# A change to a kernel

A Trainium2 kernel in Tile. Each change is traced through the code before it is run; then its result is given, and at the end why.

## The inputs

From the reference program:

~~~python
D_MODEL = 1024
BATCH = 1
SEQ = 1024
DEPTH = 1
D_MIX = D_MODEL
MLA_HEADS = 4
MLA_NOPE = 128
MLA_ROPE = 64
MLA_V = 128
MLA_WIDTH = MLA_HEADS * MLA_V
Q_LORA = 256
KV_LORA = 128
ROPE_THETA = 10000.0
Q_BLOCK = 128
RW_HEAD = 64
RW_WIDTH = D_MIX - MLA_WIDTH
RW_HEADS = RW_WIDTH // RW_HEAD
W_LORA = 64
A_LORA = 64
RW_GN_EPS = 64e-5
NORM_EPS = 1e-6
MLA_COLS = Q_LORA + KV_LORA + MLA_ROPE
RW_SHIFT_COLS = 3 * RW_WIDTH + W_LORA + A_LORA
GATE_COLS = D_MIX
D_IN = MLA_COLS + RW_SHIFT_COLS + GATE_COLS
kernel_name = 'hymba_mla_rwkv7_sandwich'
_first_inputs = setup_inputs
_narrow_inputs = setup_inputs
~~~

The reference program's inputs, by name, type and shape:

~~~text
x: float32 [1, 1024, 1024]
positions: int32 [1, 1024]
norm_pre_g: float32 [1, 1024]
w_in: float32 [1, 1024, 3136]
mla_q_norm_g: float32 [1, 256]
mla_w_uq: float32 [1, 256, 768]
mla_kv_norm_g: float32 [1, 128]
mla_w_ukv: float32 [1, 128, 1024]
rw_mu: float32 [1, 1664]
rw_w0: float32 [1, 512]
rw_w2: float32 [1, 64, 512]
rw_a0: float32 [1, 512]
rw_a2: float32 [1, 64, 512]
rw_k_k: float32 [1, 512]
rw_k_a: float32 [1, 512]
rw_r_k: float32 [1, 8, 64]
rw_ln_g: float32 [1, 512]
rw_ln_b: float32 [1, 512]
w_out: float32 [1, 1024, 1024]
norm_post_g: float32 [1, 1024]
~~~

## The kernel

This version passes the check below.

~~~python
import math
import concourse.bass as bass
import concourse.tile as tile
from concourse import mybir
F32 = mybir.dt.float32
F32R = mybir.dt.float32r
BF16 = mybir.dt.bfloat16
I32 = mybir.dt.int32
AF = mybir.ActivationFunctionType
ALU = mybir.AluOpType
AX = mybir.AxisListType
PSUM = bass.MemoryType.PSUM
DRAM = bass.MemoryType.DRAM
T = 1024
D = 1024
HALF = 512
CH = 64
NCH = HALF // CH
CO_R, CO_K, CO_V, CO_X, CO_Z = 448, 960, 1472, 1984, 2112
EPS = 1e-6
GN_EPS = 64e-5
LAM = math.exp(-0.5)
SCALE = 192 ** -0.5
V_MU_R, V_MU_K, V_MU_V, V_MU_X = 0, 4, 8, 12
V_W0, V_A0, V_KK, V_KA, V_RK, V_LG, V_LB = 13, 17, 21, 25, 29, 33, 37
V_PRE, V_QG, V_KVG = 41, 49, 51
NV = 52
C_ID, C_MA, C_CA, C_BO, C_CE, C_SC, C_IF = 0, 128, 256, 384, 512, 640, 1160
NC_ = 1192
TWO_PI_PARTS = (6.28125, 0.001934051513671875, 1.2552365660667419e-06, 1.5893254712295857e-08)
def hymba_layer(tc, x, pos, w_in, w_out, w_uq, w_ukv, vecs, w2, a2, consts, post_g, out, dbg=None):
    nc = tc.nc
    V, S, G, PE, SP = nc.vector, nc.scalar, nc.gpsimd, nc.tensor, nc.sync
    uid = [0]
    def alloc(pool, shape, tag, dt=F32, bufs=None):
        uid[0] += 1
        kw = {} if bufs is None else {"bufs": bufs}
        return pool.tile(list(shape), dt, tag=tag, name=f"{tag}_{uid[0]}", **kw)
    def bc(ap, shape):
        return ap.to_broadcast(list(shape))
    with tc.tile_pool(name="cst", bufs=1) as cp, \
            tc.tile_pool(name="dr", bufs=1, space=DRAM) as dp:
        cst = alloc(cp, (128, NC_), "cst")
        vec = alloc(cp, (128, NV), "vec")
        SP.dma_start(cst, consts)
        SP.dma_start(vec, vecs)
        ident = cst[:, C_ID:C_ID + 128]
        maskA = cst[:, C_MA:C_MA + 128]
        causal = cst[:, C_CA:C_CA + 128]
        bones = cst[:, C_BO:C_BO + 128]
        center = cst[:, C_CE:C_CE + 128]
        scmask = cst[:, C_SC:C_SC + 520]
        invf = cst[:, C_IF:C_IF + 32]
        epst = alloc(cp, (128, 2), "epst")
        V.memset(epst[:, 0:1], EPS)
        V.memset(epst[:, 1:2], GN_EPS)
        omm = alloc(cp, (128, 13), "omm")
        V.tensor_scalar(omm, vec[:, 0:13], -1.0, 1.0, ALU.mult, ALU.add)
        oka = alloc(cp, (128, 4), "oka")
        V.tensor_scalar(oka, vec[:, V_KA:V_KA + 4], -1.0, 1.0, ALU.mult, ALU.add)
        nkk = alloc(cp, (128, 4), "nkk")
        V.tensor_scalar(nkk, vec[:, V_KK:V_KK + 4], -1.0, 0.0, ALU.mult, ALU.add)
        plast = alloc(cp, (128, 13), "plast")
        V.memset(plast, 0.0)
        Sst = alloc(cp, (128, 4, 64), "Sst")
        V.memset(Sst, 0.0)
        zs = alloc(dp, (D, T), "zs")
        yrw = alloc(dp, (HALF, T), "yrw")
        cTd = alloc(dp, (2, 128, 3, HALF), "cTd")
        krd = alloc(dp, (2, 128, 4, 64), "krd")
        phase1(tc, locals())
        phase2(tc, locals())
        if dbg:
            for k_, v_ in dbg.items():
                SP.dma_start(v_, locals()[k_])
def phase1(tc, E):
    nc = tc.nc
    V, S, G, PE, SP = nc.vector, nc.scalar, nc.gpsimd, nc.tensor, nc.sync
    alloc, bc = E["alloc"], E["bc"]
    vec, omm, oka, nkk, plast, Sst = (E[k] for k in ("vec", "omm", "oka", "nkk", "plast", "Sst"))
    ident, maskA, bones, center, scmask = (E[k] for k in ("ident", "maskA", "bones", "center", "scmask"))
    epst, x, w_in, w2, a2 = (E[k] for k in ("epst", "x", "w_in", "w2", "a2"))
    zs, yrw, cTd, krd, dp = (E[k] for k in ("zs", "yrw", "cTd", "krd", "dp"))
    with tc.tile_pool(name="p1", bufs=1) as P1, \
            tc.tile_pool(name="p1ps", bufs=2, space=PSUM) as PP:
        def pj(shape=(128, 512)):
            return alloc(PP, shape, "pj", bufs=4)
        def wk(shape=(128, 512)):
            return alloc(PP, shape, "wk", bufs=2)
        def chp(shape=(128, 512)):
            return alloc(PP, shape, "ch", bufs=2)
        def col(c):
            return vec[:, c:c + 1]
        lora = {}
        for nm, src in (("w", w2), ("a", a2)):
            wf = alloc(P1, (128, 512), "wf", bufs=3)
            SP.dma_start(wf[0:64], src)
            SP.dma_start(wf[64:128], src)
            wh = alloc(P1, (128, 512), f"l{nm}h", F32R)
            wl = alloc(P1, (128, 512), f"l{nm}l", F32R)
            G.tensor_scalar(wh, wf, 1.0, 1.0, ALU.mult, ALU.mult)
            G.tensor_tensor(wl, wf, wh.bitcast(F32), ALU.subtract)
            lora[nm] = (wh, wl)
        def stage_a(h):
            uH = alloc(P1, (128, 8, HALF), "uH", F32R)
            uL = alloc(P1, (128, 8, HALF), "uL", F32R)
            for pr in range(2):
                xs = []
                for q in range(2):
                    t = h * 4 + pr * 2 + q
                    xt = alloc(P1, (128, D), "wf", bufs=3)
                    SP.dma_start(xt, x[t * 128:(t + 1) * 128, :])
                    junk = alloc(P1, (128, D), "junk", BF16)
                    ss = alloc(P1, (128, 1), "ss1", bufs=4)
                    S.activation(junk, xt, AF.Square, accum_out=ss)
                    sd = alloc(P1, (128, 1), "sd1", bufs=4)
                    S.activation(sd, ss, AF.Sqrt, bias=epst[:, 0:1], scale=1.0 / D)
                    rs = alloc(P1, (128, 1), "rs1", bufs=4)
                    V.reciprocal(rs, sd)
                    V.tensor_scalar_mul(xt, xt, rs)
                    xs.append(xt)
                for k2 in range(4):
                    ps = wk((128, 2, 256))
                    for kk in range(2):
                        kb = k2 * 2 + kk
                        for q in range(2):
                            PE.transpose(ps[:, kk, q * 128:(q + 1) * 128], xs[q][:, kb * 128:(kb + 1) * 128], ident)
                    for kk in range(2):
                        kb = k2 * 2 + kk
                        sl = slice(pr * 256, pr * 256 + 256)
                        S.activation(uH[:, kb, sl], ps[:, kk], AF.Copy, scale=col(V_PRE + kb))
                        V.scalar_tensor_tensor(uL[:, kb, sl], ps[:, kk], col(V_PRE + kb),
                                               uH[:, kb, sl].bitcast(F32), ALU.mult, ALU.subtract)
            return uH, uL
        def load_w(src, shape):
            wf = alloc(P1, shape, "wf", bufs=3)
            SP.dma_start(wf, src)
            wh = alloc(P1, shape, "wh", F32R, bufs=2)
            wl = alloc(P1, shape, "wl", F32R, bufs=2)
            G.tensor_scalar(wh, wf, 1.0, 1.0, ALU.mult, ALU.mult)
            G.tensor_tensor(wl, wf, wh.bitcast(F32), ALU.subtract)
            return wh, wl
        def proj(u, c0):
            uH, uL = u
            wh, wl = load_w(w_in[:, c0:c0 + 128].rearrange("(k p) n -> p k n", p=128), (128, 8, 128))
            ps = pj()
            n = 0
            for kb in range(8):
                for w_, u_ in ((wh, uH), (wh, uL), (wl, uH)):
                    PE.matmul(ps, w_[:, kb], u_[:, kb], start=(n == 0), stop=(n == 23))
                    n += 1
            return ps
        def shifted(ps, vi, tag, bufs):
            q = alloc(P1, (128, 512), "q", bufs=2)
            S.activation(q, ps, AF.Copy, scale=omm[:, vi:vi + 1])
            o = alloc(P1, (128, 512), tag, bufs=bufs)
            V.scalar_tensor_tensor(o[:, 1:512], ps[:, 0:511], col(vi), q[:, 1:512], ALU.mult, ALU.add)
            V.scalar_tensor_tensor(o[:, 0:1], plast[:, vi:vi + 1], col(vi), q[:, 0:1], ALU.mult, ALU.add)
            S.copy(plast[:, vi:vi + 1], ps[:, 511:512])
            return o
        def lora_in(h, u):
            px = shifted(proj(u, CO_X), V_MU_X, "px", 1)
            th = alloc(P1, (128, 512), "th")
            S.activation(th[0:64], px[0:64], AF.Tanh)
            xw = alloc(P1, (128, 512), "xw", F32R)
            xa = alloc(P1, (128, 512), "xa", F32R)
            V.tensor_copy(xw[0:64], th[0:64])
            V.tensor_tensor(xw[64:128], th[0:64], xw[0:64].bitcast(F32), ALU.subtract)
            V.tensor_copy(xa[64:128], px[64:128])
            V.tensor_tensor(xa[0:64], px[64:128], xa[64:128].bitcast(F32), ALU.subtract)
            return xw, xa
        def lora_mm(nm, xx, cb):
            wh, wl = lora[nm]
            ps = pj()
            PE.matmul(ps, wh[:, cb * 128:(cb + 1) * 128], xx, start=True, stop=False)
            PE.matmul(ps, wl[:, cb * 128:(cb + 1) * 128], xx, start=False, stop=True)
            return ps
        def group_tiles():
            return dict(
                LS=alloc(P1, (128, NCH, 2, 2, 128), "LS"),
                SV=alloc(P1, (128, NCH, 2, 2, 64), "SV"),
                BK=alloc(P1, (128, NCH, 2, 2, 64), "BK"),
                AB=alloc(P1, (128, NCH, 2, 128), "AB"),
                Dg=alloc(P1, (128, 2, NCH), "Dg", bufs=2),
                bv=[None, None],
            )
        def prep(h, u, xx, g, cl, gt):
            cb = 2 * g + cl
            LS, SV, BK, AB, Dg = (gt[k] for k in ("LS", "SV", "BK", "AB", "Dg"))
            xw, xa = xx
            pw = lora_mm("w", xw, cb)
            sg = alloc(P1, (128, NCH, 65), "sg")
            G.memset(sg[:, :, 0:1], 0.0)
            S.activation(sg[:, :, 1:65], pw.rearrange("p (c t) -> p c t", t=64), AF.Sigmoid, bias=col(V_W0 + cb))
            pa = lora_mm("a", xa, cb)
            a = alloc(P1, (128, 512), "a")
            S.activation(a, pa, AF.Sigmoid, bias=col(V_A0 + cb))
            cs = alloc(P1, (128, NCH, 65), "cs")
            V.tensor_tensor_scan(cs.rearrange("p c t -> p (c t)"), scmask, sg.rearrange("p c t -> p (c t)"),
                                 0.0, ALU.mult, ALU.add)
            Ed = alloc(P1, (128, NCH, 65), "Ed")
            S.activation(Ed, cs, AF.Exp, scale=-LAM)
            Ei = alloc(P1, (128, NCH, 64), "Ei")
            S.activation(Ei, cs[:, :, 1:65], AF.Exp, scale=LAM)
            V.tensor_copy(Dg[:, cl], Ed[:, :, 64])
            k = shifted(proj(u, CO_K + cb * 128), V_MU_K + cb, "k", 1)
            sq = alloc(P1, (128, 512), "sq")
            S.activation(sq, k, AF.Square, scale=col(V_KK + cb))
            pss = wk((128, 512))
            for c in range(NCH):
                for e in range(2):
                    r = slice(e * 64, e * 64 + 64)
                    PE.matmul(pss[r, c:c + 1], sq[r, c * 64:(c + 1) * 64], bones[r, e * 64:e * 64 + 1],
                              start=True, stop=True)
            rn = alloc(P1, (128, NCH), "rn", bufs=2)
            V.tensor_scalar_max(rn, pss[:, 0:NCH], 1e-24)
            V.reciprocal(rn, rn)
            rs = alloc(P1, (128, NCH, 2), "rs", bufs=2)
            G.memset(rs, 1.0)
            G.tensor_copy(rs[0:64, :, 0], rn[0:64])
            G.tensor_copy(rs[64:128, :, 1], rn[64:128])
            kf = alloc(P1, (128, 512), "kf")
            G.tensor_scalar(kf, a, col(V_KA + cb), oka[:, cb:cb + 1], ALU.mult, ALU.add)
            V.tensor_tensor(kf, k, kf, ALU.mult)
            aE = a
            V.tensor_tensor(aE, a, Ei.rearrange("p c t -> p (c t)"), ALU.mult)
            pl = alloc(P1, (128, NCH, 3, 64), "pl")
            k3 = k.rearrange("p (c t) -> p c t", t=64)
            V.scalar_tensor_tensor(pl[:, :, 1], k3, nkk[:, cb:cb + 1], aE.rearrange("p (c t) -> p c t", t=64),
                                   ALU.mult, ALU.mult)
            kf3 = kf.rearrange("p (c t) -> p c t", t=64)
            V.tensor_tensor(pl[0:64, :, 2], kf3[0:64], Ei[0:64], ALU.mult)
            V.tensor_tensor(pl[64:128, :, 0], kf3[64:128], Ei[64:128], ALU.mult)
            for e in range(2):
                r = slice(e * 64, e * 64 + 64)
                V.scalar_tensor_tensor(LS[r, :, cl, e, 0:64], k3[r], vec[r, V_KK + cb:V_KK + cb + 1], Ed[r, :, 0:64],
                                       ALU.mult, ALU.mult)
            rr = shifted(proj(u, CO_R + cb * 128), V_MU_R + cb, "r", 1)
            r3 = rr.rearrange("p (c t) -> p c t", t=64)
            for e in range(2):
                r = slice(e * 64, e * 64 + 64)
                V.tensor_tensor(LS[r, :, cl, e, 64:128], r3[r], Ed[r, :, 1:65], ALU.mult)
            rk = alloc(P1, (128, 512), "sq")
            V.scalar_tensor_tensor(rk, rr, col(V_RK + cb), kf, ALU.mult, ALU.mult)
            v = shifted(proj(u, CO_V + cb * 128), V_MU_V + cb, "v", 1)
            pb = pj()
            PE.matmul(pb, bones, rk, start=True, stop=True)
            bv = alloc(P1, (128, 512), "bv", bufs=3)
            V.tensor_tensor(bv, pb, v, ALU.mult)
            gt["bv"][cl] = bv
            pv = wk((128, 4, 128))
            for w_ in range(4):
                PE.transpose(pv[:, w_], v[:, w_ * 128:(w_ + 1) * 128], ident)
            S.copy(SV[64:128, 0::2, cl, 0, :], pv[0:64, :, 0:64])
            V.tensor_copy(SV[64:128, 1::2, cl, 0, :], pv[64:128, :, 0:64])
            S.copy(SV[0:64, 0::2, cl, 1, :], pv[0:64, :, 64:128])
            V.tensor_copy(SV[0:64, 1::2, cl, 1, :], pv[64:128, :, 64:128])
            for c4 in range(0, NCH, 4):
                pX = wk((128, 4, 128))
                pY = wk((128, 4, 128))
                for ci in range(4):
                    c = c4 + ci
                    for e in range(2):
                        r = slice(e * 64, e * 64 + 64)
                        o = slice(64 - e * 64, 128 - e * 64)
                        PE.matmul(pX[r, ci], pl[r, c, 1], LS[r, c, cl, e, :], start=True, stop=True)
                        PE.matmul(pY[o, ci], pl[r, c, 2 - 2 * e], LS[r, c, cl, e, :], start=True, stop=True)
                for ci in range(4):
                    c = c4 + ci
                    V.scalar_tensor_tensor(AB[:, c, cl], pX[:, ci], rn[:, c:c + 1], maskA, ALU.mult, ALU.mult)
                for e in range(2):
                    o = slice(64 - e * 64, 128 - e * 64)
                    V.tensor_tensor(LS[o, c4:c4 + 4, cl, e, :], pY[o],
                                    bc(maskA[o].unsqueeze(1), (64, 4, 128)), ALU.mult)
            for e in range(2):
                r = slice(e * 64, e * 64 + 64)
                pB = wk((128, NCH, 64))
                for c in range(NCH):
                    PE.transpose(pB[:, c], pl[r, c, 1 - e:3 - e].rearrange("p a b -> p (a b)"), ident[r, r])
                V.tensor_tensor(BK[:, :, cl, e], pB, bc(rs[:, :, e:e + 1], (128, NCH, 64)), ALU.mult)
        TT = alloc(P1, (128, NCH, 2, 64), "TT")
        G.memset(TT, 0.0)
        def inverse(h, g, gt):
            AB = gt["AB"]
            sa = alloc(E["dp"], (2, 2, NCH, 2, 32, 32), f"sa{h}{g}")
            sx = alloc(E["dp"], (2, NCH, 2, 32, 32), f"sx{h}{g}")
            st = alloc(E["dp"], (2, 2, NCH, 2, 32, 32), f"st{h}{g}")
            for e in range(2):
                for b in range(2):
                    p0 = e * 64 + b * 32
                    SP.dma_start(sa[e, b].rearrange("c l j t -> j (c l) t"),
                                 AB[p0:p0 + 32, :, :, b * 32:b * 32 + 32].rearrange("p c l t -> p (c l) t"))
            At = alloc(P1, (64, 32, 32), "At")
            SP.dma_start(At, sa.rearrange("e b c l j t -> (e b c l) j t"))
            X = alloc(P1, (64, 32, 32), "X")
            Xf = X.rearrange("p i c -> p (i c)")
            G.memset(X, 0.0)
            G.memset(Xf[:, 0::33], 1.0)
            for j in range(31):
                n, w = 31 - j, j + 1
                tmp = alloc(P1, (64, 256), "tmp", bufs=2)
                t3 = tmp[:, 0:n * w].rearrange("p (n w) -> p n w", w=w)
                V.tensor_tensor(t3, bc(At[:, j, j + 1:32].unsqueeze(2), (64, n, w)),
                                bc(X[:, j, 0:w].unsqueeze(1), (64, n, w)), ALU.mult)
                V.tensor_tensor(X[:, j + 1:32, 0:w], X[:, j + 1:32, 0:w], t3, ALU.add)
            Xt = alloc(P1, (64, 32, 32), "Xt")
            V.tensor_copy(Xt, X.rearrange("p i c -> p c i"))
            for e in range(2):
                SP.dma_start(sx[e].rearrange("c l i j -> (c l) i j"), X[e * 32:e * 32 + 16])
            SP.dma_start(st.rearrange("e b c l j t -> (e b c l) j t"), Xt)
            X1 = alloc(P1, (128, NCH, 2, 32), "X1")
            X2T = alloc(P1, (128, NCH, 32), "X2T")
            for e in range(2):
                p0 = e * 64
                SP.dma_start(X1[p0:p0 + 32].rearrange("p c l j -> p (c l) j"), sx[e].rearrange("c l i j -> i (c l) j"))
                for b in range(2):
                    SP.dma_start(TT[p0 + b * 32:p0 + b * 32 + 32, :, :, b * 32:b * 32 + 32].rearrange("p c l t -> p (c l) t"),
                                 st[e, b].rearrange("c l j t -> j (c l) t"))
                for cl in range(2):
                    q = cl * 2 + e
                    SP.dma_start(X2T[q * 32:q * 32 + 32], st[e, 1, :, cl].rearrange("c j t -> j c t"))
            pF = chp((128, NCH, 32))
            for c in range(NCH):
                for cl in range(2):
                    for e in range(2):
                        q = cl * 2 + e
                        r = slice(e * 64, e * 64 + 32)
                        PE.matmul(pF[q * 32:q * 32 + 32, c], AB[r, c, cl, 32:64], X1[r, c, cl], start=True, stop=True)
            F = alloc(P1, (128, NCH, 32), "F")
            V.tensor_copy(F, pF)
            for cl in range(2):
                pG = chp((128, NCH, 32))
                for c in range(NCH):
                    for e in range(2):
                        q = slice((cl * 2 + e) * 32, (cl * 2 + e) * 32 + 32)
                        r = slice(e * 64, e * 64 + 32)
                        PE.matmul(pG[r, c], F[q, c], X2T[q, c], start=True, stop=True)
                V.tensor_copy(TT[0:32, :, cl, 32:64], pG[0:32])
                S.copy(TT[64:96, :, cl, 32:64], pG[64:96])
        def chain(h, g, gt):
            LS, SV, BK, AB, Dg = (gt[k] for k in ("LS", "SV", "BK", "AB", "Dg"))
            YT = alloc(P1, (128, 2, HALF), "YT")
            ev = (slice(0, 64), slice(64, 128))
            G.tensor_copy(SV[0:64, 0, :, 0, :], Sst[0:64, 2 * g:2 * g + 2])
            G.tensor_copy(SV[64:128, 0, :, 1, :], Sst[64:128, 2 * g:2 * g + 2])
            for c in range(NCH):
                pR = chp((128, 2, 64))
                for cl in range(2):
                    for e in range(2):
                        PE.matmul(pR[ev[e], cl], LS[:, c, cl, e, 0:64], SV[:, c, cl, e], start=True, stop=True)
                Rs = alloc(P1, (128, 2, 64), "Rs", bufs=2)
                V.tensor_copy(Rs, pR)
                SD = alloc(P1, (128, 2, 64), "SD", bufs=2)
                for e in range(2):
                    G.tensor_tensor(SD[ev[e]], SV[ev[e], c, :, e, :], bc(Dg[ev[e], :, c:c + 1], (64, 2, 64)), ALU.mult)
                pU = chp((128, 2, 64))
                for cl in range(2):
                    for e in range(2):
                        PE.matmul(pU[ev[e], cl], TT[ev[e], c, cl], Rs[ev[e], cl], start=True, stop=True)
                pY = chp((128, 2, 64))
                for cl in range(2):
                    for e in range(2):
                        PE.matmul(pY[ev[e], cl], SV[:, c, cl, e], LS[:, c, cl, e, 64:128], start=(cl == 0), stop=False,
                                  skip_group_check=True)
                S.copy(SV[0:64, c, :, 0, :], pU[0:64])
                V.tensor_copy(SV[64:128, c, :, 1, :], pU[64:128])
                pS = chp((128, 2, 64))
                for cl in range(2):
                    for e in range(2):
                        PE.matmul(pS[ev[e], cl], BK[:, c, cl, e], SV[:, c, cl, e], start=True, stop=True)
                for cl in range(2):
                    for e in range(2):
                        PE.matmul(pY[ev[e], cl], SV[ev[e], c, cl, e], AB[ev[e], c, cl, 64:128], start=False, stop=True,
                                  skip_group_check=True)
                for e in range(2):
                    for cl in range(2):
                        dst = SV[ev[e], c + 1, cl, e, :] if c + 1 < NCH else Sst[ev[e], 2 * g + cl]
                        V.scalar_tensor_tensor(dst, pS[ev[e], cl], Dg[ev[e], cl, c:c + 1], SD[ev[e], cl],
                                               ALU.mult, ALU.add)
                S.copy(YT[:, :, c * 64:(c + 1) * 64], pY)
            for cl in range(2):
                cb = 2 * g + cl
                pc = chp()
                PE.matmul(pc, center, YT[:, cl], start=True, stop=True)
                ysq = alloc(P1, (128, 512), "ysq")
                S.activation(ysq, pc, AF.Square)
                pvv = chp()
                PE.matmul(pvv, bones, ysq, start=True, stop=True)
                rstd = alloc(P1, (128, 512), "rstd")
                S.activation(rstd, pvv, AF.Ln, bias=epst[:, 1:2], scale=1.0 / 64)
                S.activation(rstd, rstd, AF.Exp, scale=-0.5)
                yn = alloc(P1, (128, 512), "ysq")
                V.tensor_tensor(yn, pc, rstd, ALU.mult)
                V.scalar_tensor_tensor(yn, yn, col(V_LG + cb), gt["bv"][cl], ALU.mult, ALU.add)
                SP.dma_start(yrw[cb * 128:(cb + 1) * 128, h * HALF:(h + 1) * HALF], yn)
        def mla_in(h, u):
            uH, uL = u
            pss = [pj((128, 448)) for _ in range(4)]
            for k2 in range(4):
                wh, wl = load_w(w_in[k2 * 256:(k2 + 1) * 256, 0:448].rearrange("(k p) n -> p k n", p=128), (128, 2, 448))
                for t in range(4):
                    tk = slice(t * 128, (t + 1) * 128)
                    for kk in range(2):
                        kb = k2 * 2 + kk
                        PE.matmul(pss[t], uH[:, kb, tk], wh[:, kk], start=(kb == 0), stop=False, skip_group_check=True)
                        PE.matmul(pss[t], uH[:, kb, tk], wl[:, kk], start=False, stop=False, skip_group_check=True)
                        PE.matmul(pss[t], uL[:, kb, tk], wh[:, kk], start=False, stop=(kb == 7), skip_group_check=True)
            ss = alloc(P1, (128, 2, 4), "mss")
            cq = alloc(P1, (128, 4, 384), "cq")
            kr = alloc(P1, (128, 4, 64), "kr")
            for t in range(4):
                V.tensor_copy(cq[:, t], pss[t][:, 0:384])
                S.copy(kr[:, t], pss[t][:, 384:448])
                junk = alloc(P1, (128, 1024), "junk", BF16)
                S.activation(junk[:, 0:256], cq[:, t, 0:256], AF.Square, accum_out=ss[:, 0, t:t + 1])
                S.activation(junk[:, 256:384], cq[:, t, 256:384], AF.Square, accum_out=ss[:, 1, t:t + 1])
            SP.dma_start(krd[h], kr)
            S.activation(ss[:, 0], ss[:, 0], AF.Sqrt, bias=epst[:, 0:1], scale=1.0 / 256)
            S.activation(ss[:, 1], ss[:, 1], AF.Sqrt, bias=epst[:, 0:1], scale=1.0 / 128)
            V.reciprocal(ss, ss)
            for t in range(4):
                V.tensor_scalar_mul(cq[:, t, 0:256], cq[:, t, 0:256], ss[:, 0, t:t + 1])
                V.tensor_scalar_mul(cq[:, t, 256:384], cq[:, t, 256:384], ss[:, 1, t:t + 1])
            for b in range(3):
                ps = wk()
                for t in range(4):
                    PE.transpose(ps[:, t * 128:(t + 1) * 128], cq[:, t, b * 128:(b + 1) * 128], ident)
                cT = alloc(P1, (128, 512), "cT")
                S.activation(cT, ps, AF.Copy, scale=col(V_QG + b))
                SP.dma_start(cTd[h, :, b], cT)
        def zgate(h, u):
            for b in range(8):
                ps = proj(u, CO_Z + b * 128)
                zt = alloc(P1, (128, 512), "zt", bufs=2)
                S.activation(zt, ps, AF.Silu)
                SP.dma_start(zs[b * 128:(b + 1) * 128, h * HALF:(h + 1) * HALF], zt)
        for h in range(2):
            u = stage_a(h)
            xx = lora_in(h, u)
            for g in range(2):
                gt = group_tiles()
                for cl in range(2):
                    prep(h, u, xx, g, cl, gt)
                inverse(h, g, gt)
                chain(h, g, gt)
                if g == 0:
                    mla_in(h, u)
                else:
                    zgate(h, u)
def phase2(tc, E):
    nc = tc.nc
    V, S, G, PE, SP = nc.vector, nc.scalar, nc.gpsimd, nc.tensor, nc.sync
    alloc, bc = E["alloc"], E["bc"]
    vec, epst, ident, causal, invf = (E[k] for k in ("vec", "epst", "ident", "causal", "invf"))
    x, pos, w_out, w_uq, w_ukv, post_g, out = (E[k] for k in ("x", "pos", "w_out", "w_uq", "w_ukv", "post_g", "out"))
    zs, yrw, cTd, krd = (E[k] for k in ("zs", "yrw", "cTd", "krd"))
    with tc.tile_pool(name="pw", bufs=1) as PW, \
            tc.tile_pool(name="p2ps", bufs=2, space=PSUM) as PP:
        yT = alloc(PW, (128, 4, T), "yT")
        woH = alloc(PW, (128, 8, D), "woH", F32R)
        woL = alloc(PW, (128, 8, D), "woL", F32R)
        def ps_s():
            return alloc(PP, (128, 1024), "ss", bufs=2)
        def wk(shape=(128, 512)):
            return alloc(PP, shape, "wk", bufs=2)
        def acc(shape=(128, 512)):
            return alloc(PP, shape, "acc", bufs=2)
        def split(dst_h, dst_l, src, eng_h=None, eng_l=None):
            if eng_h is S:
                S.copy(dst_h, src)
            else:
                G.tensor_scalar(dst_h, src, 1.0, 1.0, ALU.mult, ALU.mult)
            (eng_l or V).tensor_tensor(dst_l, src, dst_h.bitcast(F32), ALU.subtract)
        with tc.tile_pool(name="pa", bufs=1) as PA:
            cqH = alloc(PA, (128, 2, T), "cqH", F32R)
            cqL = alloc(PA, (128, 2, T), "cqL", F32R)
            ckH = alloc(PA, (128, T), "ckH", F32R)
            ckL = alloc(PA, (128, T), "ckL", F32R)
            uqH = alloc(PA, (128, 2, 768), "uqH", F32R)
            uqL = alloc(PA, (128, 2, 768), "uqL", F32R)
            ukH = alloc(PA, (128, 1024), "ukH", F32R)
            ukL = alloc(PA, (128, 1024), "ukL", F32R)
            krT = alloc(PA, (128, 2, T), "krT", F32R)
            qrT = alloc(PA, (128, 4, T), "qrT", F32R)
            with tc.tile_pool(name="ps", bufs=1) as P2:
                posi = alloc(P2, (128, 8), "posi", I32)
                SP.dma_start(posi, pos)
                posf = alloc(P2, (128, 8), "posf")
                V.tensor_copy(posf, posi)
                sh = (128, 8, 32)
                ang = alloc(P2, sh, "ang")
                for t in range(8):
                    V.tensor_scalar_mul(ang[:, t], invf, posf[:, t:t + 1])
                kq = alloc(P2, sh, "kq")
                MAGIC = 12582912.0
                V.tensor_scalar_mul(kq, ang, 1.0 / (2 * math.pi))
                V.tensor_scalar_add(kq, kq, MAGIC)
                V.tensor_scalar_add(kq, kq, -MAGIC)
                for part in TWO_PI_PARTS:
                    V.scalar_tensor_tensor(ang, kq, -part, ang, ALU.mult, ALU.add)
                sint = alloc(P2, sh, "sint")
                cost = alloc(P2, sh, "cost")
                def wrap(dst, src, off):
                    V.tensor_scalar_add(dst, src, off)
                    V.tensor_scalar(kq, dst, math.pi, -2 * math.pi, ALU.is_gt, ALU.mult)
                    V.tensor_tensor(dst, dst, kq, ALU.add)
                    V.tensor_scalar(kq, dst, -math.pi, 2 * math.pi, ALU.is_lt, ALU.mult)
                    V.tensor_tensor(dst, dst, kq, ALU.add)
                    V.tensor_scalar(dst, dst, 3.1415925, -3.1415925, ALU.min, ALU.max)
                    S.activation(dst, dst, AF.Sin)
                wrap(sint, ang, 0.0)
                wrap(cost, ang, math.pi / 2)
                for h in range(2):
                    ct = alloc(P2, (128, 3, HALF), "ct", bufs=1)
                    SP.dma_start(ct, cTd[h])
                    sl = slice(h * HALF, (h + 1) * HALF)
                    split(cqH[:, :, sl], cqL[:, :, sl], ct[:, 0:2], S)
                    split(ckH[:, sl], ckL[:, sl], ct[:, 2], S)
                wf = alloc(P2, (128, 2, 768), "wf", bufs=2)
                SP.dma_start(wf, w_uq.rearrange("(k p) n -> p k n", p=128))
                split(uqH, uqL, wf)
                wf = alloc(P2, (128, 1024), "wf", bufs=2)
                SP.dma_start(wf, w_ukv)
                split(ukH, ukL, wf)
                krt = alloc(P2, (128, 8, 64), "krt")
                for h in range(2):
                    SP.dma_start(krt[:, h * 4:h * 4 + 4], krd[h])
                def rope(dst, src, nh, cs, sn):
                    t1 = alloc(P2, (128, 256), "rt1")
                    t2 = alloc(P2, (128, 256), "rt2")
                    n = 1
                    for s_ in src[..., 0:32].shape[1:]:
                        n *= s_
                    shp = list(src.shape[1:-1]) + [32]
                    a1 = t1[:, 0:n].rearrange("p (a b) -> p a b", b=32)
                    a2_ = t2[:, 0:n].rearrange("p (a b) -> p a b", b=32)
                    V.tensor_tensor(a1, src[:, :, 0:32], cs, ALU.mult)
                    V.tensor_tensor(a2_, src[:, :, 32:64], sn, ALU.mult)
                    V.tensor_tensor(dst[:, :, 0:32], a1, a2_, ALU.subtract)
                    t3 = alloc(P2, (128, 256), "rt1")
                    t4 = alloc(P2, (128, 256), "rt2")
                    a3 = t3[:, 0:n].rearrange("p (a b) -> p a b", b=32)
                    a4 = t4[:, 0:n].rearrange("p (a b) -> p a b", b=32)
                    V.tensor_tensor(a3, src[:, :, 32:64], cs, ALU.mult)
                    V.tensor_tensor(a4, src[:, :, 0:32], sn, ALU.mult)
                    V.tensor_tensor(dst[:, :, 32:64], a3, a4, ALU.add)
                kro = alloc(P2, (128, 8, 64), "kro")
                rope(kro, krt, 8, cost, sint)
                kst = alloc(P2, (128, 2, 8, 2, 64), "kst")
                krr = alloc(P2, (128, 8, 64), "krr", F32R)
                S.copy(krr, kro)
                for d_ in range(2):
                    G.tensor_scalar(kst[:, 0, :, d_], krr.bitcast(F32), 1.0, 1.0, ALU.mult, ALU.mult)
                    V.tensor_tensor(kst[:, 1, :, d_], kro, krr.bitcast(F32), ALU.subtract)
                for p_ in range(2):
                    for t4 in range(2):
                        ps = wk()
                        for t in range(4):
                            PE.transpose(ps[:, t * 128:(t + 1) * 128],
                                         kst[:, p_, t4 * 4 + t].rearrange("p d c -> p (d c)"), ident)
                        S.copy(krT[:, p_, t4 * 512:(t4 + 1) * 512], ps)
                uqr_h = uqH.rearrange("p k (h c) -> p k h c", c=192)
                uqr_l = uqL.rearrange("p k (h c) -> p k h c", c=192)
                for t in range(8):
                    tk = slice(t * 128, (t + 1) * 128)
                    ps = acc((128, 4, 64))
                    n = 0
                    for kb in range(2):
                        for l_, r_ in ((cqH, uqr_h), (cqH, uqr_l), (cqL, uqr_h)):
                            PE.matmul(ps, l_[:, kb, tk], r_[:, kb, :, 128:192], start=(n == 0), stop=(n == 5))
                            n += 1
                    qo = alloc(P2, (128, 4, 64), "qo", bufs=2)
                    rope(qo, ps, 4, bc(cost[:, t].unsqueeze(1), (128, 4, 32)), bc(sint[:, t].unsqueeze(1), (128, 4, 32)))
                    qs = alloc(P2, (128, 4, 2, 64), "qs", bufs=2)
                    qrr = alloc(P2, (128, 4, 64), "qrr", F32R, bufs=2)
                    S.copy(qrr, qo)
                    G.tensor_scalar(qs[:, :, 0], qrr.bitcast(F32), 1.0, 1.0, ALU.mult, ALU.mult)
                    V.tensor_tensor(qs[:, :, 1], qo, qrr.bitcast(F32), ALU.subtract)
                    pt = wk((128, 4, 128))
                    for hd in range(4):
                        PE.transpose(pt[:, hd], qs[:, hd].rearrange("p d c -> p (d c)"), ident)
                    S.copy(qrT[:, :, tk], pt)
            with tc.tile_pool(name="ph", bufs=1) as P2:
                def head(hd):
                    qT = alloc(P2, (128, 2, T), "qT", F32R)
                    kT = alloc(P2, (128, 2, T), "kT", F32R)
                    vt = alloc(P2, (128, 2, 8, 128), "vt", F32R)
                    c0 = hd * 192
                    for t2 in range(2):
                        sl = slice(t2 * 512, (t2 + 1) * 512)
                        ps = acc()
                        n = 0
                        for kb in range(2):
                            for l_, r_ in ((uqH, cqH), (uqH, cqL), (uqL, cqH)):
                                PE.matmul(ps, l_[:, kb, c0:c0 + 128], r_[:, kb, sl], start=(n == 0), stop=(n == 5))
                                n += 1
                        S.copy(qT[:, 0, sl], ps)
                        V.tensor_tensor(qT[:, 1, sl], ps, qT[:, 0, sl].bitcast(F32), ALU.subtract)
                        ps = acc()
                        k0 = hd * 256
                        for n, (l_, r_) in enumerate(((ukH, ckH), (ukH, ckL), (ukL, ckH))):
                            PE.matmul(ps, l_[:, k0:k0 + 128], r_[:, sl], start=(n == 0), stop=(n == 2))
                        S.copy(kT[:, 0, sl], ps)
                        V.tensor_tensor(kT[:, 1, sl], ps, kT[:, 0, sl].bitcast(F32), ALU.subtract)
                        ps = acc((128, 4, 128))
                        for t in range(4):
                            tk = slice(t2 * 512 + t * 128, t2 * 512 + (t + 1) * 128)
                            for n, (l_, r_) in enumerate(((ckH, ukH), (ckH, ukL), (ckL, ukH))):
                                PE.matmul(ps[:, t], l_[:, tk], r_[:, k0 + 128:k0 + 256], start=(n == 0), stop=(n == 2))
                        S.copy(vt[:, 0, t2 * 4:t2 * 4 + 4], ps)
                        V.tensor_tensor(vt[:, 1, t2 * 4:t2 * 4 + 4], ps, vt[:, 0, t2 * 4:t2 * 4 + 4].bitcast(F32), ALU.subtract)
                    for g in range(4):
                        PH = alloc(P2, (128, 8, 256), "PH", F32R)
                        PL = alloc(P2, (128, 8, 256), "PL", F32R)
                        for qi in range(2):
                            i = 2 * g + qi
                            e = (i + 1) * 128
                            tk = slice(i * 128, e)
                            sc = ps_s()
                            for b0 in range(0, e, 512):
                                b1 = min(e, b0 + 512)
                                ks = slice(b0, b1)
                                for n, (l_, r_) in enumerate((
                                        (qT[:, 0, tk], kT[:, 0, ks]), (qT[:, 0, tk], kT[:, 1, ks]), (qT[:, 1, tk], kT[:, 0, ks]),
                                        (qrT[:, hd, tk], krT[:, 0, ks]), (qrT[:, hd, tk], krT[:, 1, ks]))):
                                    PE.matmul(sc[:, ks], l_, r_, start=(n == 0), stop=(n == 4))
                            V.tensor_tensor(sc[:, tk], sc[:, tk], causal, ALU.add)
                            mx = alloc(P2, (128, 1), "mx", bufs=4)
                            V.reduce_max(mx, sc[:, 0:e], axis=AX.X)
                            V.tensor_scalar_mul(mx, mx, -SCALE)
                            pr = alloc(P2, (128, T), "pr", bufs=2)
                            sm = alloc(P2, (128, 1), "sm", bufs=4)
                            S.activation(pr[:, 0:e], sc[:, 0:e], AF.Exp, bias=mx, scale=SCALE, accum_out=sm)
                            V.reciprocal(sm, sm)
                            V.tensor_scalar_mul(pr[:, 0:e], pr[:, 0:e], sm)
                            for b0 in range(0, i + 1, 4):
                                nb = min(4, i + 1 - b0)
                                pt = wk((128, 4, 128))
                                for j in range(nb):
                                    PE.transpose(pt[:, j], pr[:, (b0 + j) * 128:(b0 + j + 1) * 128], ident)
                                o = slice(qi * 128, qi * 128 + 128)
                                S.copy(PH[:, b0:b0 + nb, o], pt[:, 0:nb])
                                V.tensor_tensor(PL[:, b0:b0 + nb, o], pt[:, 0:nb], PH[:, b0:b0 + nb, o].bitcast(F32), ALU.subtract)
                        py = acc((128, 256))
                        nk = 2 * g + 2
                        for j in range(nk):
                            o = slice(128, 256) if j == nk - 1 else slice(0, 256)
                            for n, (l_, r_) in enumerate(((vt[:, 0, j], PH[:, j, o]), (vt[:, 0, j], PL[:, j, o]), (vt[:, 1, j], PH[:, j, o]))):
                                PE.matmul(py[:, o], l_, r_, start=(j == 0 and n == 0), stop=(j == nk - 1 and n == 2),
                                          skip_group_check=True)
                        zt = alloc(P2, (128, 256), "zt", bufs=2)
                        tk = slice(g * 256, (g + 1) * 256)
                        SP.dma_start(zt, zs[hd * 128:(hd + 1) * 128, tk])
                        V.tensor_tensor(yT[:, hd, tk], py, zt, ALU.mult)
                for hd in range(4):
                    head(hd)
        with tc.tile_pool(name="po", bufs=1) as P2:
            for kb in range(8):
                wf = alloc(P2, (128, D), "wf", bufs=2)
                SP.dma_start(wf, w_out[kb * 128:(kb + 1) * 128, :])
                split(woH[:, kb], woL[:, kb], wf, None, G)
            pg = alloc(P2, (128, D), "pg")
            SP.dma_start(pg, post_g.partition_broadcast(128))
            for t in range(8):
                tk = slice(t * 128, (t + 1) * 128)
                xr = alloc(P2, (128, D), "xr", bufs=2)
                SP.dma_start(xr, x[tk, :])
                yw = alloc(P2, (128, 4, 128), "yw", bufs=2)
                SP.dma_start(yw, yrw[:, tk].rearrange("(c p) t -> p c t", p=128))
                zw = alloc(P2, (128, 4, 128), "zw", bufs=2)
                SP.dma_start(zw, zs[HALF:, tk].rearrange("(c p) t -> p c t", p=128))
                for cb in range(4):
                    V.scalar_tensor_tensor(yw[:, cb], yw[:, cb], vec[:, V_LB + cb:V_LB + cb + 1], zw[:, cb], ALU.add, ALU.mult)
                wH = alloc(P2, (128, 8, 128), "ywH", F32R, bufs=2)
                wL = alloc(P2, (128, 8, 128), "ywL", F32R, bufs=2)
                split(wH[:, 0:4], wL[:, 0:4], yT[:, :, tk], S, G)
                split(wH[:, 4:8], wL[:, 4:8], yw, S, G)
                po = ps_s()
                for nb in range(2):
                    ns = slice(nb * 512, (nb + 1) * 512)
                    n = 0
                    for kb in range(8):
                        for l_, r_ in ((wH, woH), (wH, woL), (wL, woH)):
                            PE.matmul(po[:, ns], l_[:, kb], r_[:, kb, ns], start=(n == 0), stop=(n == 23))
                            n += 1
                junk = alloc(P2, (128, D), "junk", BF16)
                ss = alloc(P2, (128, 1), "oss", bufs=2)
                S.activation(junk, po, AF.Square, accum_out=ss)
                S.activation(ss, ss, AF.Sqrt, bias=epst[:, 0:1], scale=1.0 / D)
                V.reciprocal(ss, ss)
                o = alloc(P2, (128, D), "o", bufs=2)
                V.scalar_tensor_tensor(o, po, ss, pg, ALU.mult, ALU.mult)
                G.tensor_tensor(o, o, xr, ALU.add)
                SP.dma_start(out[tk, :], o)
INV_FREQ = [
    1.0, 0.7498942017555237, 0.5623413324356079, 0.4216965138912201, 0.3162277638912201, 0.23713737726211548,
    0.17782793939113617, 0.1333521455526352, 0.10000000149011612, 0.0749894231557846, 0.05623413249850273,
    0.04216964915394783, 0.03162277489900589, 0.023713737726211548, 0.017782794311642647, 0.013335213996469975,
    0.009999999776482582, 0.007498942315578461, 0.005623413249850273, 0.0042169648222625256, 0.003162277629598975,
    0.0023713738191872835, 0.0017782794311642647, 0.0013335214462131262, 0.0010000000474974513, 0.0007498941849917173,
    0.000562341301701963, 0.0004216965171508491, 0.0003162277571391314, 0.00023713737027719617, 0.00017782794020604342,
    0.0001333521504420787]
def _constants():
    import numpy as np
    c = np.zeros((128, NC_), np.float32)
    p = np.arange(128)
    c[:, C_ID:C_ID + 128] = np.eye(128)
    j, t = (p % 64)[:, None], np.arange(64)[None, :]
    c[:, C_MA:C_MA + 64] = j < t
    c[:, C_MA + 64:C_MA + 128] = j <= t
    c[:, C_CA:C_CA + 128] = np.where(p[:, None] >= p[None, :], 0.0, -1e30)
    same = (p[:, None] // 64) == (p[None, :] // 64)
    c[:, C_BO:C_BO + 128] = same
    c[:, C_CE:C_CE + 128] = np.eye(128) - same / 64.0
    c[:, C_SC:C_SC + 520] = (np.arange(520) % 65 != 0)[None, :]
    c[:, C_IF:C_IF + 32] = np.array(INV_FREQ, np.float32)[None, :]
    return c
def _arrays(inputs):
    import numpy as np
    g = {k: np.asarray(v) for k, v in inputs.items()}
    def cols(v):
        return np.asarray(v).reshape(-1, 128).T
    mu = g["rw_mu"][0]
    vecs = np.concatenate([
        cols(mu[0:512]), cols(mu[512:1024]), cols(mu[1024:1536]), cols(mu[1536:1664]),
        cols(g["rw_w0"][0]), cols(g["rw_a0"][0]), cols(g["rw_k_k"][0]), cols(g["rw_k_a"][0]),
        cols(g["rw_r_k"][0]), cols(g["rw_ln_g"][0]), cols(g["rw_ln_b"][0]),
        cols(g["norm_pre_g"][0]), cols(g["mla_q_norm_g"][0]), cols(g["mla_kv_norm_g"][0])], axis=1)
    return {
        "x": g["x"][0], "pos": g["positions"].reshape(8, 128).T, "w_in": g["w_in"][0], "w_out": g["w_out"][0],
        "w_uq": g["mla_w_uq"][0], "w_ukv": g["mla_w_ukv"][0], "vecs": vecs, "w2": g["rw_w2"][0], "a2": g["rw_a2"][0],
        "consts": _constants(), "post_g": g["norm_post_g"][0],
    }
def kernel(**inputs):
    import numpy as _np
    import concourse.bacc as _bacc
    import concourse.tile as _tile
    from concourse import mybir as _mybir
    from concourse.bass_utils import run_bass_kernel_spmd as _run
    nc = _bacc.Bacc("TRN2", target_bir_lowering=False, num_devices=1)
    arrays, args = {}, []
    for name, a in _arrays(inputs).items():
        a = _np.ascontiguousarray(a)
        arrays[f"in_{name}_dram"] = a
        args.append(nc.dram_tensor(f"in_{name}_dram", a.shape, _mybir.dt.from_np(a.dtype), kind="ExternalInput").ap())
    o = nc.dram_tensor("out_0_dram", (T, D), _mybir.dt.float32, kind="ExternalOutput").ap()
    with _tile.TileContext(nc) as tc:
        hymba_layer(tc, *args, o)
    r = _run(nc, [arrays], core_ids=[0])
    return r.results[0]["out_0_dram"].reshape(1, T, D)
~~~

## The check

Each version is built for the chip and then run in the instruction-level simulator with its race detector on. The run must end, and the outputs must be finite and agree with the reference within bounds. A version can fail by a data race, a semaphore race, a deadlock, NaN or inf, wrong values, a read of memory that it has not written, or a refusal by the build. The simulator fills memory that was never written with NaN and refuses most reads of bytes that still belong to an earlier tile. Tile gives a tile its slot at its first write; tiles of one tag take their slots in the order in which the code first writes them, while other ready work may be reordered; a deadlock over slots is found when the kernel is built.

## Change 1, to the kernel above

~~~diff
--- before.py
+++ after.py
@@ -84,11 +84,11 @@
     with tc.tile_pool(name="p1", bufs=1) as P1, \
             tc.tile_pool(name="p1ps", bufs=2, space=PSUM) as PP:
         def pj(shape=(128, 512)):
-            return alloc(PP, shape, "pj", bufs=4)
+            return alloc(PP, shape, "pj", bufs=3)
         def wk(shape=(128, 512)):
             return alloc(PP, shape, "wk", bufs=2)
         def chp(shape=(128, 512)):
-            return alloc(PP, shape, "ch", bufs=2)
+            return alloc(PP, shape, "ch", bufs=3)
         def col(c):
             return vec[:, c:c + 1]
         lora = {}
@@ -348,6 +348,11 @@
                 for cl in range(2):
                     for e in range(2):
                         PE.matmul(pR[ev[e], cl], LS[:, c, cl, e, 0:64], SV[:, c, cl, e], start=True, stop=True)
+                pY = chp((128, 2, 64))
+                for cl in range(2):
+                    for e in range(2):
+                        PE.matmul(pY[ev[e], cl], SV[:, c, cl, e], LS[:, c, cl, e, 64:128], start=(cl == 0), stop=False,
+                                  skip_group_check=True)
                 Rs = alloc(P1, (128, 2, 64), "Rs", bufs=2)
                 V.tensor_copy(Rs, pR)
                 SD = alloc(P1, (128, 2, 64), "SD", bufs=2)
@@ -357,11 +362,6 @@
                 for cl in range(2):
                     for e in range(2):
                         PE.matmul(pU[ev[e], cl], TT[ev[e], c, cl], Rs[ev[e], cl], start=True, stop=True)
-                pY = chp((128, 2, 64))
-                for cl in range(2):
-                    for e in range(2):
-                        PE.matmul(pY[ev[e], cl], SV[:, c, cl, e], LS[:, c, cl, e, 64:128], start=(cl == 0), stop=False,
-                                  skip_group_check=True)
                 S.copy(SV[0:64, c, :, 0, :], pU[0:64])
                 V.tensor_copy(SV[64:128, c, :, 1, :], pU[64:128])
                 pS = chp((128, 2, 64))
@@ -428,8 +428,8 @@
                 cT = alloc(P1, (128, 512), "cT")
                 S.activation(cT, ps, AF.Copy, scale=col(V_QG + b))
                 SP.dma_start(cTd[h, :, b], cT)
-        def zgate(h, u):
-            for b in range(8):
+        def zgate(h, u, b0, b1):
+            for b in range(b0, b1):
                 ps = proj(u, CO_Z + b * 128)
                 zt = alloc(P1, (128, 512), "zt", bufs=2)
                 S.activation(zt, ps, AF.Silu)
@@ -445,8 +445,9 @@
                 chain(h, g, gt)
                 if g == 0:
                     mla_in(h, u)
+                    zgate(h, u, 0, 3)
                 else:
-                    zgate(h, u)
+                    zgate(h, u, 3, 8)
 def phase2(tc, E):
     nc = tc.nc
     V, S, G, PE, SP = nc.vector, nc.scalar, nc.gpsimd, nc.tensor, nc.sync
~~~

### Trace

1. Hunks in order.
 - `pj`: tag "pj" goes from 4 PSUM slots to 3.
 - `chp`: tag "ch" goes from 2 slots to 3.
 - `chain`: the `pY` allocation and its four opening matmuls move from after the `pU` matmuls to directly after the `pR` matmuls.
 - `zgate` gains `b0, b1` and loops over `range(b0, b1)`.
 - The driver calls `zgate(h, u, 0, 3)` after `mla_in` when g is 0, and `zgate(h, u, 3, 8)` when g is 1.

2. Does PSUM still fit? Each tile is at most 128 x 512 fp32, which is 2 KiB or one bank; (128, 448) pads to one. The tags need pj 3 + wk 2 + ch 3 = 8 banks. The Trainium skill's PSUM page gives 8 banks per partition, so the space is exactly used and no more.

3. Who holds "pj" tiles at one time? In `proj`, one `ps` is written by 24 matmuls and then drained by `shifted` or by `AF.Silu`. `lora_mm` and `pb` likewise hold one each. Their readers follow without needing another "pj" tile, so three slots carry `lora_in`, `prep` and `zgate`.

4. `mla_in` differs: `pss = [pj((128, 448)) for _ in range(4)]`. First writes come in the k2 = 0 pass:
 - t = 0 writes pss[0] with `start=(kb == 0)` and takes a first slot.
 - t = 1 and t = 2 take the other two slots, once earlier tiles are drained.
 - t = 3 must write pss[3] and needs the slot of one of the three, pss[0] for example.

5. When is pss[0] released? Its readers are `V.tensor_copy(cq[:, t], pss[t][:, 0:384])` and `S.copy(kr[:, t], pss[t][:, 384:448])` at t = 0. Both read the finished sum, so they depend on the k2 = 3 matmul into pss[0], where `stop=(kb == 7)`. In code order that matmul stands after the k2 = 0 write of pss[3].

6. Could the scheduler escape by running pss[0]'s later matmuls ahead of pss[3]? Those need the weights of k2 = 1, 2, 3. `load_w` gives `wh` and `wl` with `bufs=2`. The k2 = 0 pair occupies one slot and k2 = 1 the other. The k2 = 2 pair needs one of these two slots, and the release of either waits for every reader of its pair, among them `PE.matmul(pss[t], uH[:, kb, tk], wh[:, kk], ...)` at t = 3, which writes pss[3], the tile that waits for a "pj" slot.

7. The cycle is therefore closed: pss[3]'s first write waits for pss[0] (or pss[1], pss[2], in the same position) to be released. That release waits for the k2 = 3 matmuls. Those wait for weights past k2 = 1, which wait for the k2 = 0 or the k2 = 1 weights to be released by pss[3]'s matmuls. No ready work breaks it, because all three "pj" holders are unfinished sums in this same loop. It is met at h = 0, g = 0, the first `mla_in`.

8. Remaining place: the moved `pY`. Does it read state that changes? It reads `SV[:, c, cl, e]`, whose state half is overwritten only later by `S.copy(SV[0:64, c, :, 0, :], pU[0:64])` and its V partner. The earlier position still precedes those writes, so the operand is the old one as before.

9. Do the accumulation bits of `pY` survive the longer open group? The cl = 0 matmuls have start set and clear the bits of their bank and quadrants; cl = 1 lands on clear columns and overwrites. The halves e = 0 and e = 1 sit in different quadrants. `pU` and `pS` are other tiles, hence other banks, so their own starts do not clear `pY`. The closing `start=False` matmuls add onto it.

10. Slots of "ch" over one trip: pR, pY, pU take three. pS takes pR's slot, freed by `V.tensor_copy(Rs, pR)`. At c = 1, pR takes pY's slot, freed by the `YT` copy after the closing matmuls; those need pU's copies and no new "ch" tile. A middle trip and c = 7 rotate in the same manner. The tail holds `pc` and `pvv` only, and `inverse` holds pF, then pG twice.

11. Does the `zgate` split cover everything? Blocks 0..2 and 3..7 give 8 blocks per half, for both h. `u` is alive until the next `stage_a`, since uH has one slot and its last readers are in the g = 1 `zgate`. Each `zs` block is still written once.

12. Weighing: the chain move and gate split hold by steps 8 to 11. The "pj" reduction leaves four simultaneous accumulators on three slots, with the reordering escape shut by `bufs=2` on the weights. This occurs on every schedule and precedes any run, so the forecast is a slot deadlock that should be found while the kernel is built.

Verdict before the run: it deadlocks (chance of passing: 2 in 100).

### Result

The version deadlocked.

~~~text
DeadlockException: Deadlock detected!
Tile sg_339_1822 (needed by I-1823, InstMemset from kernel.py::193) is waiting for a slot of tag 'sg' of pool 'p1' (bufs=1); all of that tag's slots are held by sg_298_1572.
Tile wh_259_1345 (needed by I-1347, InstTensorScalarPtr from kernel.py::140) is waiting for a slot of tag 'wh' of pool 'p1' (bufs=2); all of that tag's slots are held by wh_253_1285, wh_256_1315.
Tile wf_282_1496 (needed by I-1497, InstDMACopy from kernel.py::137) is waiting for a slot of tag 'wf' of pool 'p1' (bufs=3); all of that tag's slots are held by wf_258_1343, wf_261_1373, wf_277_1462.
Tile pj_251_1282 (needed by I-1307, InstMatmult from kernel.py::405) is waiting for a slot of tag 'pj' of pool 'p1ps' (bufs=3); all of that tag's slots are held by pj_248_1279, pj_249_1280, pj_250_1281.
Tile rs_566_2992 (needed by I-2993, InstMemset from kernel.py::219) is waiting for a slot of tag 'rs' of pool 'p1' (bufs=2); all of that tag's slots are held by rs_313_1646, rs_354_1896.
Tile X_636_3424 (needed by I-3425, InstMemset from kernel.py::297) is waiting for a slot of tag 'X' of pool 'p1' (bufs=1); all of that tag's slots are held by X_383_2078.
If the tiles on a line above must be live at the same time, raise bufs= for their tag or give some of them another tag.
  line 748, in kernel: with _tile.TileContext(nc) as tc:
~~~

## Trying a fix

Step 7 found it: pj_251_1282 is pss[3], shut out by pj_248, pj_249 and pj_250 under bufs=3; wh_259_1345, the k2 = 2 weight, waits behind wh_253 and wh_256. A fourth accumulator bank is needed; "wk" has one and, unlike "ch", does not wait on the chain.

~~~diff
--- before.py
+++ after.py
@@ -396,5 +396,5 @@
         def mla_in(h, u):
             uH, uL = u
-            pss = [pj((128, 448)) for _ in range(4)]
+            pss = [pj((128, 448)) for _ in range(3)] + [wk((128, 448))]
             for k2 in range(4):
                 wh, wl = load_w(w_in[k2 * 256:(k2 + 1) * 256, 0:448].rearrange("(k p) n -> p k n", p=128), (128, 2, 448))
~~~

The k2 = 0 pass can now write all four sums, so its weights are released and k2 = 2 loads. Earlier "wk" tiles in prep drain without mla_in; the later transposes follow with one slot free and another after the pss[3] copies. PSUM stays at 3 + 2 + 3 = 8 banks. The remaining risk is a fault in the moved pY or split gate that the deadlock hid, which steps 8 to 11 make unlikely. Chance of passing: 93 in 100.

The patched version passed the check.

The run confirms that a fourth bank lets all four sums open; the patched version was not run on a chip. The patch cures the fault for the check and keeps the change whole. It gives up one of two "wk" slots while pss[3] is open. "A fourth accumulator bank is needed" is too strong: four slots each for `wh` and `wl` would also break the cycle, space untested.

## Why change 1 failed

A tile waits for a slot of its tag until every access to one of the holders is done; the message names the waiting tiles and their holders. The passing kernel had `bufs=4` on "pj", one slot for each sum that `mla_in` keeps open through all four `k2` trips, so two weight slots sufficed. The other waits in the message are likely consequences.

On a chip. The build stops while the instructions are being ordered, so no program exists and nothing reaches a chip.

The trace in hindsight. Steps 4 to 7 decided it, and the message names both halves of the cycle. One claim in step 10 rests on a guess: "At c = 1, pR takes pY's slot". Tile may take any free slot, and `pU`'s, released by the two copies into `SV`, may serve as well, so the rotation is not fixed; the finding does not depend on it. The trace named no second fault. The patched version keeps the moved `pY`, three `ch` slots and the `zgate` split and passed with them together, so the run bears out the conclusions of steps 8 to 11 for the simulator, though no run tested any of those hunks alone.

To carry over. When a tag's `bufs` is cut, count the tiles of that tag that the code keeps live at once, such as the open sums here, and check whether a second tag with few slots, such as the weights here, stops them from finishing early.
